# A change to a kernel

A Trainium2 kernel in raw Bass. Each change is traced through the code before it is run; then its result is given, and at the end why.

## The inputs

From the reference program:

~~~python
D_MODEL = 1024
BATCH = 1
SEQ = 1024
DEPTH = 1
N_META = 16
CHUNK = 128
Q_BLOCK = 128
PAD = CHUNK - N_META
D_SSD = 2 * D_MODEL
SSD_HEAD_DIM = 64
H_SSD = D_SSD // SSD_HEAD_DIM
SSD_GROUPS = 4
D_STATE = 128
CONV_K = 4
CONV_DIM = D_SSD + 2 * SSD_GROUPS * D_STATE
H_ATT = 16
ATT_HEAD_DIM = 64
D_ATT = H_ATT * ATT_HEAD_DIM
N_COLS = D_SSD + CONV_DIM + H_SSD + D_ATT + 3 * D_ATT + H_ATT + 2 * D_MODEL
EPS = 1e-6
PLE_DIM = 256
HEAD_DIM = 64
DIFF_HEADS = 4
DIFF_QK = 2 * HEAD_DIM
DIFF_V = 2 * HEAD_DIM
DIFF_WIDTH = DIFF_HEADS * DIFF_V
DIL_HEADS = 8
DIL_WIDTH = DIL_HEADS * HEAD_DIM
DIL_PATTERNS = ((128, 1), (512, 4), (2048, 16))
MIX_WIDTH = DIFF_WIDTH + DIL_WIDTH
NORM_EPS = 1e-6
MASK_VALUE = -1e30
IN_SPLIT_SIZES = (
    DIFF_HEADS * DIFF_QK,
    DIFF_HEADS * DIFF_QK,
    DIFF_WIDTH,
    DIL_WIDTH,
    DIL_WIDTH,
    DIL_WIDTH,
    MIX_WIDTH,
)
IN_WIDTH = sum(IN_SPLIT_SIZES)
_drawn_inputs = setup_inputs
def setup_inputs(seed=0):
    out = dict(first_inputs(seed))
    for name, value in second_inputs(seed + 1).items():
        if name != "x":
            out[name + "_2"] = value
    return out
def setup_inputs(seed=0):
    import zlib
    import numpy as np
    out = dict(_drawn_inputs(seed))
    spreads = {}
    factors = {'mix_norm_g_2': 6.635,
     'diff_q_norm_g_2': 8.0,
     'diff_k_norm_g_2': 8.0,
     'lambda_q1_2': 6.07,
     'lambda_k1_2': 4.399,
     'lambda_k2_2': 3.909,
     'diff_sub_norm_g_2': 8.0,
     'dil_q_norm_g_2': 8.0,
     'dil_k_norm_g_2': 8.0,
     'ple_norm_g_2': 8.0}
    for name, (base, spread) in spreads.items():
        noise = np.random.default_rng([zlib.crc32(name.encode()), seed]).standard_normal(out[name].shape)
        drawn = base * np.exp(spread * noise) if base else spread * noise
        out[name] = __import__('jax').numpy.asarray(drawn.astype(out[name].dtype))
    for name, factor in factors.items():
        out[name] = (out[name] * factor).astype(out[name].dtype)
    return out
~~~

## The kernel

This version passes the check below. Parts that the changes do not touch are left out, as marked.

~~~python
import concourse.bass as bass
from concourse import mybir
from contextlib import ExitStack
import math
F32 = mybir.dt.float32
F32R = mybir.dt.float32r
BF16 = mybir.dt.bfloat16
ALU = mybir.AluOpType
ACT = mybir.ActivationFunctionType
P = 128
D = 1024
T = 1024
META = 16
L = META + T
KT = D // P
CH = T // P
# ... lines 17 to 27 left out
def semaphore(nc, ctx, name):
    USED.append(ctx.enter_context(nc.semaphore(name)))
    return USED[-1]
# ... lines 31 to 40 left out
    def __init__(self, eng, sem, per=0, i=0):
        self.eng, self.sem, self.per, self.i, self.n = eng, sem, per, i, 0
# ... lines 43 to 50 left out
def gemm_k(nc, out, w_hi, w_lo, a_hi, a_lo, k, kk=KT):
    nc.tensor.matmul(out, w_hi[:, k], a_hi, start=(k == 0), stop=False)
    nc.tensor.matmul(out, w_hi[:, k], a_lo, start=False, stop=False)
    return nc.tensor.matmul(out, w_lo[:, k], a_hi, start=False, stop=(k == kk - 1))
def gemm(nc, out, w_hi, w_lo, a_hi, a_lo, kk=KT, first=True, final=True):
    for k in range(kk):
        nc.tensor.matmul(out, w_hi[:, k], a_hi(k), start=(k == 0 and first), stop=False)
        nc.tensor.matmul(out, w_hi[:, k], a_lo(k), start=False, stop=False)
        last = nc.tensor.matmul(out, w_lo[:, k], a_hi(k), start=False, stop=(k == kk - 1 and final))
    return last
# ... lines 61 to 63 left out
class Weights:
    def __init__(self, nc, ctx, name, raw_slots=4):
        self.nc, self.R = nc, raw_slots
        self.raw = ctx.enter_context(nc.sbuf_tensor(name + "_raw", [P, raw_slots, KT, P], F32))
        self.hi = ctx.enter_context(nc.sbuf_tensor(name + "_hi", [P, 2, KT, P], F32R))
        self.lo = ctx.enter_context(nc.sbuf_tensor(name + "_lo", [P, 2, KT, P], F32R))
# ... lines 70 to 75 left out
        self.used = s("_used")
# ... lines 77 to 80 left out
    def load(self, eng, i, per, n, src):
        eng.wait_ge(self.raw_free, i * per + n + 1)
        eng.dma_start(self.raw[:, n % self.R].rearrange("p k n -> p (k n)"), src).then_inc(self.loaded[n % self.R], 16)
# ... lines 84 to 94 left out
    def wait(self, eng, i, per, n):
        eng.wait_ge(self.ready, i * per + n + 1)
def norm_phase(nc, K, name, xT, cols, pieces, gain, u_hi, u_lo):
    C = cols
    with ExitStack() as ctx:
        sq = ctx.enter_context(nc.sbuf_tensor(name + "_sq", [P, 2, C], F32))
        rs = ctx.enter_context(nc.sbuf_tensor(name + "_rs", [P, C], F32))
# ... lines 102 to 104 left out
        squared, summed, rooted, inverted = s("_squared"), s("_summed"), s("_rooted"), s("_inverted")
        scaled, hi_ok, lo_ok = s("_scaled"), s("_hi"), s("_lo")
        block = ctx.enter_context(nc.Block())
        ps = K.psum
# ... lines 109 to 151 left out
        turned, copied = s("x_turned"), s("x_copied")
        ms = s("eps_set")
        block = ctx.enter_context(nc.Block())
        ps = K.psum
# ... lines 156 to 202 left out
        sb = lambda n, sh, dt=F32: ctx.enter_context(nc.sbuf_tensor(n, sh, dt))
# ... lines 204 to 217 left out
        w_in, w_split, proj, V, A, G, X, pemm, st = (s("dtf_" + n) for n in
            ["loaded", "wsplit", "projected", "dve", "act", "pool", "x", "pe", "stored"])
        block = ctx.enter_context(nc.Block())
        ps = K.psum
# ... lines 222 to 317 left out
                nc.vector.tensor_copy(sm[:, g, 2], B["sp"][:, :, h])
# ... lines 319 to 323 left out
        sb = lambda n, sh, dt=F32: ctx.enter_context(nc.sbuf_tensor(n, sh, dt))
        W = Weights(nc, ctx, "ws", 2)
# ... lines 326 to 336 left out
        par = sb("conv_par", [P, GROUPS, 38])
        s = lambda n: semaphore(nc, ctx, "s1_" + n)
        par_in, small_ok = s("par_in"), s("small_ok")
        proj_ok, raw_ok, conv_ok, silu_ok = s("proj"), s("raw"), s("conv"), s("silu")
# ... lines 341 to 344 left out
        h_ok, t_ok, y_ok, y1_ok = s("h"), s("t"), s("y"), s("y1")
        b_ok, exp_ok, xst_ok = s("btok"), s("exp"), s("xst")
        u_ok, sq_ok, norm_sum, rooted, yf_ok, stored = s("u"), s("sq"), s("normsum"), s("rooted"), s("yf"), s("stored")
        dchain = s("dve_chain")
        block = ctx.enter_context(nc.Block())
        ps = K.psum
        bank = lambda n, w=512: ps[:, 512 * n:512 * n + w]
        w_src = K.d["w_ssd"].rearrange("(g n) p k -> g n p k", g=GROUPS)
        y_dst = K.s["y"].rearrange("(g f) p t -> g f p t", g=GROUPS)
# ... lines 354 to 600 left out
        sb = lambda n, sh, dt=F32: ctx.enter_context(nc.sbuf_tensor(n, sh, dt))
        W = Weights(nc, ctx, "wo1", 4)
# ... lines 603 to 607 left out
        hi_ok, lo_ok, done, copied, stored = s("hi"), s("lo"), s("done"), s("copied"), [s("stored0"), s("stored1")]
        block = ctx.enter_context(nc.Block())
        ps = K.psum
# ... lines 611 to 668 left out
def run_passes(eng, n, one):
    with eng.Fori(0, n // 2 - 1) as i:
        one(i * 2, 0, True)
        one(i * 2 + 1, 1, True)
    one(n - 2, 0, True)
    one(n - 1, 1, False)
def fox_phase(nc, K, u_hi, u_lo):
    PAIRS = ATT_H // 2
    NB = 16
    step = [(b // 8, b % 8) for b in range(NB)]
    keys = lambda i: META + P * (i + 1)
    groups = [(b, k0, min(4, step[b][1] + 2 - k0)) for b in range(NB) for k0 in range(0, step[b][1] + 2, 4)]
    NG = len(groups)
    last_of = [max(x for x in range(NG) if groups[x][0] == b) for b in range(NB)]
    by_act = [x % 2 == 1 for x in range(NG)]
    n_act, n_dve = sum(by_act), NG - sum(by_act)
    units = [(0, a, b) for a, b in HALVES] + [(1, a, b) for a, b in THIRDS] + [(2, a, b) for a, b in THIRDS] + \
            [(3, a, b) for a, b in HALVES]
    NU, USES, PER = len(units), len(units) + 3, len(units) + 5
    items = [(u, k) for u in range(NU) for k in range(KT)] + [(NU + m, 0) for m in range(3)]
    share = lambda x: items[len(items) * x // NG:len(items) * (x + 1) // NG]
    with ExitStack() as ctx:
        sb = lambda n, sh, dt=F32: ctx.enter_context(nc.sbuf_tensor(n, sh, dt))
        W = Weights(nc, ctx, "wf", 2)
        qT, kT, vT, zT = sb("f_qT", [P, 2, T]), sb("f_kT", [P, 2, L]), sb("f_vT", [P, L]), sb("f_zT", [P, 2, T])
        vtok = sb("f_v", [P, 2, CH + 1, P])
        ncb = sb("f_decay", [P, 2, 2, L])
        S = sb("f_scores", [P, 3, L])
        pt = sb("f_pT", [P, 2, 4, P])
        otok = sb("f_o", [P, CH, P])
        yt = sb("f_y", [P, T])
        mx, nm, ls, rl = (sb(n, [P, 2, NB]) for n in ("f_max", "f_negmax", "f_sum", "f_rsum"))
        s = lambda n: semaphore(nc, ctx, "f_" + n)
        nc_in = [s("decay_in0"), s("decay_in1")]
        mm6, free6, carried = s("bank6_full"), s("bank6_free"), s("carried")
        qk_ok, ttr_ok, neg_ok, exp_ok = s("qk"), s("biased"), s("negmax"), s("exp")
        turned, copy_dve, copy_act, pv_ok = s("turned"), s("copy_dve"), s("copy_act"), s("pv")
        rl_ok, o_ok, z_ok, stored = s("rl"), s("o"), s("z"), s("stored")
        block = ctx.enter_context(nc.Block())
        ps = K.psum
        sbase = lambda i: 0 if i % 2 else 1536
        TB, FB, OB = 2560, 3072, 3584
        w_src = K.d["w_fox"].rearrange("(g n) p k -> g n p k", n=8)
        nc_src = K.s["nc"].rearrange("(g j) l -> g j l", j=4)
        def wait_copy(eng, p, x):
            if by_act[x]:
                eng.wait_ge(copy_act, p * n_act + x // 2 + 1)
            else:
                eng.wait_ge(copy_dve, p * n_dve + x // 2 + 1)
# ... lines 718 to 767 left out
            def turn(p, x):
                b, k0, n = groups[x]
                if k0 == 0:
                    pe.wait_ge(exp_ok, p * NB + b + 1)
                if x >= 1:
                    wait_copy(pe, p, x - 1)
                for m in range(n):
                    c = 0 if k0 + m == 0 else META + P * (k0 + m - 1)
                    last = nc.tensor.transpose(ps[:, TB + P * m:TB + P * (m + 1)], S[:, b % 3, c:c + P], K.ident[:, :])
                last.then_inc(turned, 1)
            def values(p, r, x):
                b, k0, n = groups[x]
                j, i = step[b]
                if k0 == 0:
                    pe.wait_ge(o_ok, p * NB + b + 1)
                wait_copy(pe, p, x)
                for m in range(n):
                    kb = k0 + m
                    rows, c = (META, CH) if kb == 0 else (P, kb - 1)
                    last = nc.tensor.matmul(ps[:, OB:OB + 64], pt[0:rows, x % 2, m], vtok[0:rows, r, c, 64 * j:64 * j + 64],
                                            start=(kb == 0), stop=(kb == i + 1))
                last.then_inc(pv_ok, 1)
# ... lines 790 to 817 left out
        def _(act):
# ... lines 819 to 832 left out
            def exps(p, r, b):
                n = keys(step[b][1])
                act.wait_ge(neg_ok, p * NB + b + 1)
                nc.scalar.activation(S[:, b % 3, 0:n], S[:, b % 3, 0:n], ACT.Exp, bias=nm[:, r, b:b + 1],
                                     accum_out=ls[:, r, b:b + 1]).then_inc(exp_ok, 1)
            def one(p, r, more):
# ... lines 839 to 857 left out
            def y_dst(p):
# ... lines 859 to 867 left out
        def _(dve):
# ... lines 869 to 872 left out
            def biased(p, r, b):
                j, i = step[b]
                n = keys(i)
                if b == 0:
                    dve.wait_ge(nc_in[r], p * 16 + 32 - 16 * r)
                dve.wait_ge(qk_ok, p * NB + b + 1)
                dve.wait_ge(turned, p * NG + last_of[b - 3] + 1 - (NG if b < 3 else 0) + NG)
                dve.sem_inc(carried, 1)
                nc.vector.tensor_tensor_reduce(out=S[:, b % 3, 0:n], in0=ps[:, sbase(i):sbase(i) + n], in1=ncb[:, r, j, 0:n],
                                               scale=0.125, scalar=-3e38, op0=ALU.add, op1=ALU.max,
                                               accum_out=mx[:, r, b:b + 1]).then_inc(ttr_ok, 1)
                dve.wait_ge(ttr_ok, p * NB + 2 * NB + b + 1)
                nc.vector.tensor_scalar(nm[:, r, b:b + 1], mx[:, r, b:b + 1], -1.0, None, ALU.mult).then_inc(neg_ok, 1)
            def one(p, r, more):
# ... lines 887 to 907 left out
            def output(p, r, b):
                j, i = step[b]
                dve.wait_ge(exp_ok, p * NB + b + 1)
                nc.vector.reciprocal(rl[:, r, b:b + 1], ls[:, r, b:b + 1]).then_inc(rl_ok, 1)
                dve.wait_ge(rl_ok, p * NB + b + 1)
                dve.wait_ge(pv_ok, p * NG + last_of[b] + 1)
                nc.vector.tensor_scalar(otok[:, i, 64 * j:64 * j + 64], ps[:, OB:OB + 64], rl[:, r, b:b + 1], None,
                                        ALU.mult).then_inc(o_ok, 1)
# ... lines 916 to 918 left out
def merge_phase(nc, K, u_hi, u_lo):
    with ExitStack() as ctx:
        sb = lambda n, sh, dt=F32: ctx.enter_context(nc.sbuf_tensor(n, sh, dt))
        W = Weights(nc, ctx, "wm", 3)
# ... lines 923 to 926 left out
        bias = sb("m_bias", [P, 2 * KT])
# ... lines 928 to 930 left out
        stored = [s("stored0"), s("stored1")]
        block = ctx.enter_context(nc.Block())
        ps = K.psum
        w_src = K.d["w_merge"].rearrange("(g n) p k -> g n p k", n=6)
        def store(act, f):
            act.wait_ge(m_ok, f + 1)
            act.dma_start(K.s["merged"][f], pssd[:, f % 2]).then_inc(stored[f % 2], 16)
            if f + 2 < KT:
                act.wait_ge(stored[f % 2], 16 * (f // 2 + 1))
                act.dma_start(pssd[:, f % 2], K.s["pssd"][f + 2]).then_inc(p_in[f % 2], 16)
# ... lines 941 to 1026 left out
def linear_phase(nc, K, name, src, w_src, dst, raw_slots=4):
    with ExitStack() as ctx:
        sb = lambda n, sh, dt=F32: ctx.enter_context(nc.sbuf_tensor(name + n, sh, dt))
        W = Weights(nc, ctx, name + "w", raw_slots)
# ... lines 1031 to 1035 left out
        ps = K.psum
# ... lines 1037 to 1066 left out
        def _(act):
# ... lines 1068 to 1070 left out
            for u in range(2 * KT):
                act.wait_ge(unit, u + 1)
                nc.scalar.activation(dst[:, u // 2, 512 * (u % 2):512 * (u % 2 + 1)], ps[:, 512 * (u % 8):512 * (u % 8 + 1)],
                                     ACT.Copy).then_inc(copied, 1)
# ... lines 1075 to 1079 left out
def residual_phase(nc, K, o, gain, xr):
    with ExitStack() as ctx:
        sb = lambda n, sh, dt=F32: ctx.enter_context(nc.sbuf_tensor(n, sh, dt))
        sq, rs = sb("r_sq", [P, 2, T]), sb("r_rs", [P, T])
        s = lambda n: semaphore(nc, ctx, "r_" + n)
        x_in, squared, summed, rooted, inv, scaled, added = (s(n) for n in ["xin", "squared", "summed", "rooted", "inv", "scaled", "added"])
        block = ctx.enter_context(nc.Block())
        ps = K.psum
# ... lines 1088 to 1091 left out
        def _(act):
            for k in range(KT):
                if k >= 2:
                    act.wait_ge(summed, k - 1)
                nc.scalar.activation(sq[:, k % 2], o[:, k], ACT.Square).then_inc(squared, 1)
            act.wait_ge(summed, KT)
            for h in range(2):
                nc.scalar.activation(rs[:, 512 * h:512 * (h + 1)], ps[:, 512 * h:512 * (h + 1)], ACT.Sqrt, scale=1.0 / D,
                                     bias=K.eps[:, 0:1]).then_inc(rooted, 1)
        @block.tensor
        def _(pe):
            for k in range(KT):
                pe.wait_ge(squared, k + 1)
                for h in range(2):
                    last = nc.tensor.matmul(ps[:, 512 * h:512 * (h + 1)], K.ones[:, :], sq[:, k % 2, 512 * h:512 * (h + 1)],
                                            start=(k == 0), stop=(k == KT - 1))
                last.then_inc(summed, 1)
        @block.vector
        def _(dve):
            dve.wait_ge(rooted, 2)
            nc.vector.reciprocal(rs[:, :], rs[:, :]).then_inc(inv, 1)
            dve.wait_ge(inv, 1)
            for k in range(KT):
                nc.vector.scalar_tensor_tensor(o[:, k], o[:, k], gain[:, k:k + 1], rs[:, :], ALU.mult, ALU.mult).then_inc(scaled, 1)
            dve.wait_ge(x_in, 16)
            for k in range(KT):
                dve.wait_ge(scaled, k + 1)
                nc.vector.tensor_tensor(xr[:, k], xr[:, k], o[:, k], ALU.add).then_inc(added, 1)
def mixer_phase(nc, K, name, dil, u_hi, u_lo):
    NPASS, NB, NI = 4, 16, 8
# ... lines 1122 to 1160 stand in the diff
            sp.dma_start(dist[:, :], K.d["dist"]).then_inc(par_in, 16)
            if dil:
# ... lines 1163 to 1171 stand in the diff
                for n in range(4):
                    W.split(pool, h, 4, n)
# ... lines 1174 to 1380 stand in the diff
        sb = lambda n, sh: ctx.enter_context(nc.sbuf_tensor("lam_" + n, sh, F32))
        v, pr, e, par = sb("v", [P, 4, 64]), sb("pr", [P, 2, 64]), sb("e", [P, 2]), sb("par", [P, 3])
        s = lambda n: semaphore(nc, ctx, "lam_" + n)
        v_in, V, A = s("in"), s("dve"), s("act")
        block = ctx.enter_context(nc.Block())
        @block.sync
        def _(sp):
            sp.dma_start(v[:, :, :].rearrange("p a b -> p (a b)"), K.d["lambdas"].to_broadcast([P, 256])).then_inc(v_in, 16)
            sp.dma_start(par[:, :], K.d["par_diff"]).then_inc(v_in, 16)
        @block.scalar
        def _(act):
            act.wait_ge(V, 2)
            nc.scalar.activation(e[:, :], e[:, :], ACT.Exp).then_inc(A, 1)
        @block.vector
        def _(dve):
            ch = Chain(dve, V)
            dve.wait_ge(v_in, 32)
            vv = v[:, :, :].rearrange("p (a b) n -> p a b n", b=2)
# ... lines 1399 to 1401 left out
            ch.link(nc.vector.tensor_tensor(K.neglam[:, :], e[:, 1:2], e[:, 0:1], ALU.subtract))
            ch.link(nc.vector.tensor_scalar(K.neglam[:, :], K.neglam[:, :], -LAM0, None, ALU.add))
            ch.link(nc.vector.tensor_scalar(K.outgain[:, :], par[:, 2:3], 1.0 - LAM0, None, ALU.mult))
def add_phase(nc, K, xr, o):
    with ExitStack() as ctx:
        added = semaphore(nc, ctx, "added2")
        block = ctx.enter_context(nc.Block())
        @block.vector
        def _(dve):
            for k in range(KT):
                nc.vector.tensor_tensor(xr[:, k], xr[:, k], o[:, k], ALU.add).then_inc(added, 1)
def final_phase(nc, K, u_hi, u_lo, xr):
    with ExitStack() as ctx:
        sb = lambda n, sh, dt=F32: ctx.enter_context(nc.sbuf_tensor("g_" + n, sh, dt))
        W = Weights(nc, ctx, "gw", 4)
        p_in = sb("p", [P, CH, 2 * P])
        pT, p_hi, p_lo = sb("pT", [P, 2, T]), sb("p_hi", [P, 2, T], F32R), sb("p_lo", [P, 2, T], F32R)
        pw, pw_hi, pw_lo = sb("pw", [P, KT, 2 * P]), sb("pw_hi", [P, KT, 2, P], F32R), sb("pw_lo", [P, KT, 2, P], F32R)
        gate = sb("gate", [P, T])
        ot = sb("out", [P, 2, CH, P])
        s = lambda n: semaphore(nc, ctx, "g_" + n)
        in_p, in_w, pturn, p_ok, p_hi_ok, p_lo_ok, w_hi_ok, w_lo_ok = (s(n) for n in
            ["in_p", "in_w", "pturn", "p_ok", "p_hi", "p_lo", "w_hi", "w_lo"])
        gate_mm, ple_mm, sig_ok, prod_ok, sum_ok, turned, copied = (s(n) for n in
            ["gate_mm", "ple_mm", "sig", "prod", "sum", "turned", "copied"])
        stored = [s("stored0"), s("stored1")]
        block = ctx.enter_context(nc.Block())
        ps = K.psum
# ... lines 1430 to 1462 left out
        def _(pe):
# ... lines 1464 to 1472 left out
            def turn(f):
                pe.wait_ge(sum_ok, f + 1)
                for h in range(2):
                    if f >= 1:
                        pe.wait_ge(copied, 2 * f + h - 1)
                    for m in range(4):
                        last = nc.tensor.transpose(ps[:, 2048 + 512 * h + P * m:2048 + 512 * h + P * (m + 1)],
                                                   xr[:, f, 512 * h + P * m:512 * h + P * (m + 1)], K.ident[:, :])
                    last.then_inc(turned, 1)
# ... lines 1482 to 1529 left out
def program(nc, d, s):
    K = Kernel(d, s)
    with ExitStack() as top:
        sb = lambda n, sh, dt=F32: top.enter_context(nc.sbuf_tensor(n, sh, dt))
        K.psum = top.enter_context(nc.psum_tensor("psum", [P, 4096], F32))
        K.ident, K.tri, K.ones = sb("ident", [P, P]), sb("tri", [P, P]), sb("ones", [P, P])
        K.identb, K.maskb = sb("identb", [P, P], BF16), sb("maskb", [P, P], BF16)
        K.eps = sb("eps", [P, 1])
        K.mask = sb("mask", [P, P])
        K.pairs = sb("pairs", [P, P])
        K.neglam, K.outgain = sb("neglam", [P, 1]), sb("outgain", [P, 1])
        K.gains = sb("gains", [P, 4 * KT])
        with ExitStack() as one:
            sb1 = lambda n, sh, dt=F32: one.enter_context(nc.sbuf_tensor(n, sh, dt))
            u_hi, u_lo = sb1("u_hi", [P, KT, L], F32R), sb1("u_lo", [P, KT, L], F32R)
# ... lines 1545 to 1597 left out
def kernel(**inputs):
# ... lines 1599 to 1602 left out
    I = {k: np.asarray(v) for k, v in inputs.items()}
    g = lambda n: I[n][0]
    A = {}
# ... lines 1606 to 1640 left out
    dist = np.abs(np.arange(P)[:, None] + (T - P) - np.arange(2 * T - P)[None, :])
# ... lines 1642 to 1650 left out
    for n, a in A.items():
        a = np.ascontiguousarray(a)
        arrays["in_" + n] = a
        ins[n] = (nc.dram_tensor("in_" + n, a.shape, mb.dt.from_np(a.dtype), kind="ExternalInput").ap())
    ins["out"] = nc.dram_tensor("out_0", (1, T, D), F32, kind="ExternalOutput").ap()
# ... lines 1656 to 1664 left out
~~~

## The check

Each version is built for the chip and then run in the instruction-level simulator with its race detector on. The run must end, and the outputs must be finite and agree with the reference within bounds. A version can fail by a data race, a semaphore race, a deadlock, NaN or inf, wrong values, a read of memory that it has not written, or a refusal by the build. The simulator fills memory that was never written with NaN and refuses most reads of bytes that still belong to an earlier tile. The race detector takes semaphore waits and drains, with what follows from them, as order. Queue order serves between TensorE's matmuls and transposes, except in the row-tile case below; on another engine it does not order a compute instruction's write after an earlier compute instruction's read, whatever the distance. It also counts as data races, when nothing orders them, two engines on one PSUM bank and 32-partition quadrant, reads included; two matmuls from different row tiles of one tiling mode into one bank and quadrant; and two Pool instructions in which different Q7 cores both read or both write the same 16 partitions, the cores being counted from each operand's start partition. A wait on an engine's compute instruction covers its earlier compute instructions. Most reads of SBUF or PSUM bytes last written under another tensor's name are refused, padding included.

## Change 1, to the kernel above

~~~diff
--- before.py
+++ after.py
@@ -1122,39 +1122,57 @@
     step = [(b // 8, b % 8) for b in range(NB)] if dil else [(b % 2, b // 2) for b in range(NB)]
     LEN = 2 * T - P
     NT = NB if dil else NI
+    SPR = NB // NT
+    NS = 3 if dil else 4
     VW = 64 if dil else P
+    NG = 2 * NT
+    by_act = [x % 2 == 1 or not dil for x in range(NG)]
+    n_act, n_dve = sum(by_act), NG - sum(by_act)
+    units = [(t, 512 * h, 512 * (h + 1)) for t in range(4) for h in range(2)]
+    NU, USES, PER = len(units), len(units) + 2, len(units) + 4
+    SUMS = 10
+    items = []
+    for u in range(NU):
+        items += [(u, k) for k in range(4)] + ([(SUMS + u - 1, 0)] if 1 <= u <= 4 else []) + [(u, k) for k in range(4, KT)]
+    items += [(NU, 0), (NU + 1, 0)]
+    TAIL = 9
+    body, tail = items[:-TAIL], items[-TAIL:]
+    share = lambda x: body[len(body) * x // NG:len(body) * (x + 1) // NG]
     with ExitStack() as ctx:
         sb = lambda n, sh, dt=F32: ctx.enter_context(nc.sbuf_tensor(name + n, sh, dt))
         W = Weights(nc, ctx, name + "w", 2)
-        qk, vT, zT = sb("_qk", [P, 2, T]), sb("_vT", [P, T]), sb("_zT", [P, T])
-        vtok = sb("_v", [P, CH, P])
+        qk = sb("_qk", [P, 2, 2, T])
+        vT, zT = sb("_vT", [P, T]), sb("_zT", [P, 2, T])
+        vtok = sb("_v", [P, 2, CH, P])
         dist = sb("_dist", [P, LEN])
         count = sb("_count", [P, LEN]) if dil else None
-        bias = sb("_bias", [P, 2 if dil else 1, LEN])
-        slopes = sb("_slopes", [P, 8])
-        par = sb("_par", [P, 3])
-        S = sb("_scores", [P, 4, T])
-        sq, rs = S[:, 0:2], S[:, 2:4]
+        bias = sb("_bias", [P, LEN])
+        slopes, par = sb("_slopes", [P, 8]), sb("_par", [P, 3])
+        S = sb("_scores", [P, NS, T])
+        sq = sb("_sq", [P, 2, 512])
         pt = sb("_pT", [P, 2, 4, P])
         otok = sb("_o", [P, CH, P])
         osq = sb("_osq", [P, P])
-        yt = vT
-        mx, nm, ls, rl = (sb(n, [P, NB]) for n in ("_max", "_negmax", "_sum", "_rsum"))
-        oss, ors = sb("_oss", [P, NI]), sb("_ors", [P, NI])
-        s = lambda n: semaphore(nc, ctx, name + n)
-        par_in, proj, proj_ok, squared, summed, rooted, inv, qk_ready = (s("_" + n) for n in
-            ["par", "proj", "proj_ok", "squared", "summed", "rooted", "inv", "qk_ready"])
-        vturn, v_ok, bias_ok, qk_ok, ttr_ok, neg_ok, exp_ok, carried = (s("_" + n) for n in
-            ["vturn", "v_ok", "bias_ok", "qk_ok", "ttr", "neg", "exp", "carried"])
-        turned, pt0, pt1, pv_ok, rl_ok, part_ok, w_ok, o_ok, ss_ok, or_ok, on_ok, oturn, y_ok, stored = (s("_" + n) for n in
-            ["turned", "pt0", "pt1", "pv", "rl", "part", "w", "o", "ss", "or", "on", "oturn", "y", "stored"])
+        mx, nm, ls, rl = (sb(n, [P, 2, NB]) for n in ("_max", "_negmax", "_sum", "_rsum"))
+        oss = sb("_oss", [P, NI])
+        s = lambda n: semaphore(nc, ctx, name + "_" + n)
+        par_in, mm6, free6, squared, summed, logged, rooted, normed = (s(n) for n in
+            ["par", "bank6_full", "bank6_free", "squared", "summed", "logged", "rooted", "normed"])
+        bias_ok, qk_ok, ttr_ok, neg_ok, exp_ok, carried = (s(n) for n in ["bias", "qk", "biased", "negmax", "exp", "carried"])
+        turned, copy_act, copy_dve, pv_ok, rl_ok, part_ok, w_ok, o_ok, ss_ok, on_ok, z_ok = (s(n) for n in
+            ["turned", "copy_act", "copy_dve", "pv", "rl", "part", "w", "o", "ss", "on", "z"])
+        stored = [s("stored0"), s("stored1")]
         block = ctx.enter_context(nc.Block())
         ps = K.psum
+        TB, SB, FB, OB = 2048, 2560, 3072, 3584
         w_src = (K.d["w_dil"] if dil else K.d["w_diff"]).rearrange("(g n) p k -> g n p k", g=NPASS)
         tile0 = 4 if dil else 0
-        y_dst = K.s["mix"]
-        units = [(t, 512 * h, 512 * (h + 1)) for t in range(4) for h in range(2)]
         n_par = 4 if dil else 3
+        def wait_copy(eng, p, x):
+            if by_act[x]:
+                eng.wait_ge(copy_act, p * n_act + sum(by_act[:x]) + 1)
+            else:
+                eng.wait_ge(copy_dve, p * n_dve + x - sum(by_act[:x]) + 1)
         @block.sync
         def _(sp):
             W.credits_raw(sp)
@@ -1163,9 +1181,18 @@
                 sp.dma_start(count[:, :], K.d["count"]).then_inc(par_in, 16)
             sp.dma_start(slopes[:, :], K.d["slopes_dil"] if dil else K.d["slopes_diff"]).then_inc(par_in, 16)
             sp.dma_start(par[:, :], K.d["par_dil"] if dil else K.d["par_diff"]).then_inc(par_in, 16)
-            with sp.Fori(0, NPASS) as h:
+            def store(p):
+                sp.wait_ge(free6, p * PER + PER + (USES if p + 1 < NPASS else 0) + 3)
+                sp.dma_start(K.s["mix"][tile0 + p], zT[:, p % 2]).then_inc(stored[p % 2], 16)
+            for p in range(NPASS):
                 for n in range(4):
-                    W.load(sp, h, 4, n, w_src[h, n])
+                    if n == 2 and p >= 2:
+                        store(p - 2)
+                    W.load(sp, p, 4, n, w_src[p, n])
+            store(NPASS - 2)
+            store(NPASS - 1)
+            for r in range(2):
+                sp.wait_ge(stored[r], 16 * NPASS // 2 + 16)
         @block.gpsimd
         def _(pool):
             with pool.Fori(0, NPASS) as h:
@@ -1174,207 +1201,268 @@
         @block.tensor
         def _(pe):
             W.credits_used(pe)
-            with pe.Fori(0, NPASS) as h:
-                pe.wait_ge(y_ok, h * 2 + 2)
-                for u, (t, a, b) in enumerate(units):
-                    if u % 2 == 0:
-                        W.wait(pe, h, 4, t)
-                    if u >= 4:
-                        pe.wait_ge(proj_ok, h * 8 + u - 3)
-                    gemm(nc, ps[:, 512 * (u % 4):512 * (u % 4 + 1)], W.hi[:, t % 2], W.lo[:, t % 2],
-                         lambda k: u_hi[:, k, a:b], lambda k: u_lo[:, k, a:b]).then_inc(proj, 1)
-                    if u % 2 == 1:
-                        pe.wait_ge(proj, h * 8 + u + 1)
-                        pe.sem_inc(W.used, 1)
-                    if u in (3, 5):
-                        m = (u - 3) // 2
-                        pe.wait_ge(squared, h * 2 + m + 1)
-                        for f in range(2):
-                            last = nc.tensor.matmul(ps[:, 2048 + 1024 * m + 512 * f:2048 + 1024 * m + 512 * (f + 1)], K.pairs[:, :],
-                                                    sq[:, m, 512 * f:512 * (f + 1)], start=True, stop=True)
-                        last.then_inc(summed, 1)
-                pe.wait_ge(proj_ok, h * 8 + 6)
-                pe.wait_ge(rooted, h * 2 + 2)
-                for c in range(CH):
-                    last = nc.tensor.transpose(ps[:, 2048 + P * c:2048 + P * (c + 1)], vT[:, P * c:P * (c + 1)], K.ident[:, :])
-                last.then_inc(vturn, 1)
-                pe.wait_ge(proj_ok, h * 8 + 8)
-                pe.wait_ge(qk_ready, h * 2 + 2)
-                def scores(b):
-                    j, i = step[b]
-                    if b >= 2:
-                        pe.wait_ge(ttr_ok, h * NB + b - 1)
-                    for f in range(2):
-                        last = nc.tensor.matmul(ps[:, 1024 * (b % 2) + 512 * f:1024 * (b % 2) + 512 * (f + 1)],
-                                                qk[64 * j:64 * j + 64, 0, P * i:P * (i + 1)],
-                                                qk[64 * j:64 * j + 64, 1, 512 * f:512 * (f + 1)], start=True, stop=True)
-                    last.then_inc(qk_ok, 1)
-                def turn(r, g):
-                    x = 2 * r + g
-                    slot = r % 4 if dil else 2 * r % 4
-                    if g == 0:
-                        pe.wait_ge(exp_ok if dil else w_ok, h * NT + r + 1)
-                    if r >= 1:
-                        pe.wait_ge(pt1 if g else pt0, h * NT + r)
+            def project(p, r, item):
+                u, k = item
+                if u >= SUMS:
+                    n = u - SUMS
+                    pe.wait_ge(logged, p * 4 + n + 1)
+                    pe.wait_ge(squared, p * 4 + n + 1)
+                    nc.tensor.matmul(ps[:, SB:SB + 512], K.pairs[:, :], sq[:, n % 2], start=True, stop=True).then_inc(summed, 1)
+                    return
+                if k == 0:
+                    pe.wait_ge(free6, p * PER + u + 1)
+                if u < NU:
+                    t, a, b = units[u]
+                    if k == 0 and u % 2 == 0:
+                        W.wait(pe, p, 4, t)
+                    last = gemm_k(nc, ps[:, FB:FB + b - a], W.hi[:, t % 2], W.lo[:, t % 2], u_hi[:, k, a:b], u_lo[:, k, a:b], k)
+                    if k == KT - 1:
+                        last.then_inc(mm6, 1)
+                else:
                     for m in range(4):
-                        last = nc.tensor.transpose(ps[:, 2048 + 512 * g + P * m:2048 + 512 * g + P * (m + 1)],
-                                                   S[:, slot, 512 * g + P * m:512 * g + P * (m + 1)], K.ident[:, :])
-                    last.then_inc(turned, 1)
-                def values(r, g):
-                    j = step[r][0] if dil else 0
-                    if g == 0 and r >= 1:
-                        pe.wait_ge(o_ok, h * NT + r)
-                    pe.wait_ge(pt1 if g else pt0, h * NT + r + 1)
+                        c = 4 * (u - NU) + m
+                        last = nc.tensor.transpose(ps[:, FB + P * m:FB + P * (m + 1)], vT[:, P * c:P * (c + 1)], K.ident[:, :])
+                    last.then_inc(mm6, 1)
+            def scores(p, r, b):
+                j, i = step[b]
+                pe.wait_ge(ttr_ok, p * NB + b + 1)
+                if b == 0:
+                    pe.wait_ge(normed, p * 4 + 4)
+                for f in range(2):
+                    last = nc.tensor.matmul(ps[:, 1024 * (b % 2) + 512 * f:1024 * (b % 2) + 512 * (f + 1)],
+                                            qk[64 * j:64 * j + 64, r, 0, P * i:P * (i + 1)],
+                                            qk[64 * j:64 * j + 64, r, 1, 512 * f:512 * (f + 1)], start=True, stop=True)
+                last.then_inc(qk_ok, 1)
+            def turn(p, x):
+                rd, g = x // 2, x % 2
+                if g == 0:
+                    pe.wait_ge(exp_ok if dil else w_ok, p * NT + rd + 1)
+                if x >= 1:
+                    wait_copy(pe, p, x - 1)
+                for m in range(4):
+                    last = nc.tensor.transpose(ps[:, TB + P * m:TB + P * (m + 1)],
+                                               S[:, rd * SPR % NS, 512 * g + P * m:512 * g + P * (m + 1)], K.ident[:, :])
+                last.then_inc(turned, 1)
+            def values(p, r, x):
+                rd, g = x // 2, x % 2
+                j = step[rd][0] if dil else 0
+                if g == 0:
+                    pe.wait_ge(o_ok, p * NT + rd + 1)
+                wait_copy(pe, p, x)
+                for m in range(4):
+                    last = nc.tensor.matmul(ps[:, OB:OB + VW], pt[:, x % 2, m], vtok[:, r, 4 * g + m, 64 * j:64 * j + VW],
+                                            start=(g == 0 and m == 0), stop=(g == 1 and m == 3))
+                last.then_inc(pv_ok, 1)
+            def one(p, r, more):
+                for x in range(NG):
+                    turn(p, x)
+                    if x % 2 == 0:
+                        for b in range(x // 2 * SPR + 2, x // 2 * SPR + 2 + SPR):
+                            if b < NB:
+                                scores(p, r, b)
+                    if more:
+                        for item in share(x):
+                            project(p + 1, 1 - r, item)
+                    if x >= 1:
+                        values(p, r, x - 1)
+                values(p, r, NG - 1)
+                if more:
+                    scores(p + 1, 1 - r, 0)
+                    scores(p + 1, 1 - r, 1)
+                    for item in tail:
+                        project(p + 1, 1 - r, item)
+                if dil:
+                    pe.wait_ge(o_ok, p * NT + NT + 1)
+                else:
+                    pe.wait_ge(on_ok, p + 1)
+                for hf in range(2):
+                    pe.wait_ge(free6, p * PER + PER + (USES if more else 0) + hf + 1)
                     for m in range(4):
-                        last = nc.tensor.matmul(ps[:, 3072:3072 + VW], pt[:, g, m], vtok[:, 4 * g + m, 64 * j:64 * j + VW],
-                                                start=(g == 0 and m == 0), stop=(g == 1 and m == 3))
-                    last.then_inc(pv_ok, 1)
-                scores(0)
-                scores(1)
-                pe.wait_ge(v_ok, h + 1)
-                for r in range(NT):
-                    nxt = [r + 2] if dil else [2 * r + 2, 2 * r + 3]
-                    turn(r, 0)
-                    turn(r, 1)
-                    if nxt[0] < NB:
-                        scores(nxt[0])
-                    values(r, 0)
-                    if len(nxt) > 1 and nxt[1] < NB:
-                        scores(nxt[1])
-                    values(r, 1)
-                for hf in range(2):
-                    pe.wait_ge(o_ok if dil else on_ok, h * NT + NT if dil else h + 1)
-                    for m in range(4):
-                        last = nc.tensor.transpose(ps[:, 512 * hf + P * m:512 * hf + P * (m + 1)], otok[:, 4 * hf + m], K.ident[:, :])
-                    last.then_inc(oturn, 1)
+                        last = nc.tensor.transpose(ps[:, FB + P * m:FB + P * (m + 1)], otok[:, 4 * hf + m], K.ident[:, :])
+                    last.then_inc(mm6, 1)
+            for item in items:
+                project(0, 0, item)
+            scores(0, 0, 0)
+            scores(0, 0, 1)
+            pe.wait_ge(free6, USES + 1)
+            pe.sem_inc(mm6, 2)
+            run_passes(pe, NPASS, one)
         @block.scalar
         def _(act):
-            with act.Fori(0, NPASS) as h:
-                for u, (t, a, b) in enumerate(units):
-                    if u == 4:
-                        act.wait_ge(stored, h * 16 + 16)
-                    act.wait_ge(proj, h * 8 + u + 1)
-                    dst = [qk[:, 0, a:b], qk[:, 1, a:b], vT[:, a:b], zT[:, a:b]][t]
-                    nc.scalar.activation(dst, ps[:, 512 * (u % 4):512 * (u % 4 + 1)], ACT.Silu if t == 3 else ACT.Copy).then_inc(proj_ok, 1)
-                    if u in (1, 3):
-                        m = u // 2
-                        act.wait_ge(proj_ok, h * 8 + u + 1)
-                        nc.scalar.activation(sq[:, m], qk[:, m], ACT.Square).then_inc(squared, 1)
-                    if u == 5:
-                        for m in range(2):
-                            act.wait_ge(summed, h * 2 + m + 1)
-                            nc.scalar.activation(rs[:, m], ps[:, 2048 + 1024 * m:3072 + 1024 * m], ACT.Sqrt, scale=1.0 / 64,
-                                                 bias=K.eps[:, 0:1]).then_inc(rooted, 1)
-                act.wait_ge(vturn, h + 1)
-                nc.scalar.activation(vtok[:, :, :].rearrange("p c n -> p (c n)"), ps[:, 2048:3072], ACT.Copy).then_inc(v_ok, 1)
-                def exps(b):
-                    act.wait_ge(neg_ok, h * NB + b + 1)
-                    nc.scalar.activation(S[:, b % 4], S[:, b % 4], ACT.Exp, bias=nm[:, b:b + 1],
-                                         accum_out=ls[:, b:b + 1]).then_inc(exp_ok, 1)
-                def copy(r, g):
-                    act.wait_ge(turned, h * 2 * NT + 2 * r + g + 1)
-                    if r >= 1:
-                        act.wait_ge(pv_ok, h * 2 * NT + 2 * r - 1 + g)
-                    nc.scalar.activation(pt[:, g].rearrange("p m n -> p (m n)"), ps[:, 2048 + 512 * g:2048 + 512 * (g + 1)],
-                                         ACT.Copy).then_inc(pt1 if g else pt0, 1)
-                exps(0)
-                exps(1)
-                for r in range(NT):
-                    if not dil:
-                        copy(r, 0)
-                    copy(r, 1)
-                    for b in ([r + 2] if dil else [2 * r + 2, 2 * r + 3]):
-                        if b < NB:
-                            exps(b)
-                    if not dil:
-                        act.wait_ge(o_ok, h * NT + r + 1)
-                        nc.scalar.activation(osq[:, :], otok[:, r], ACT.Square, accum_out=oss[:, r:r + 1]).then_inc(ss_ok, 1)
-                        act.wait_ge(ss_ok, h * (NT + 1) + r + 1)
+            act.sem_inc(free6, 1)
+            act.sem_inc(logged, 1)
+            def serve(p, r, item):
+                u, k = item
+                if u >= SUMS:
+                    n = u - SUMS
+                    act.wait_ge(summed, p * 4 + n + 1)
+                    nc.scalar.activation(sq[:, n % 2], ps[:, SB:SB + 512], ACT.Ln, scale=1.0 / 64, bias=K.eps[:, 0:1]).then_inc(logged, 1)
+                    act.wait_ge(logged, p * 4 + n + 2)
+                    nc.scalar.activation(sq[:, n % 2], sq[:, n % 2], ACT.Exp, scale=-0.5).then_inc(rooted, 1)
+                elif u >= NU:
+                    act.wait_ge(mm6, p * PER + u + 1)
+                    c = 4 * (u - NU)
+                    nc.scalar.activation(vtok[:, r, c:c + 4].rearrange("p c n -> p (c n)"), ps[:, FB:FB + 512], ACT.Copy).then_inc(free6, 1)
+                elif k == KT - 1:
+                    act.wait_ge(mm6, p * PER + u + 1)
+                    t, a, b = units[u]
+                    if u % 2 == 1:
+                        act.sem_inc(W.used, 1)
+                    if u < 4:
+                        act.wait_ge(normed, p * 4 + u - 2 + 1 + 2)
+                        nc.scalar.activation(sq[:, u % 2], ps[:, FB:FB + 512], ACT.Square).then_inc(squared, 1)
+                    if u == 6:
+                        act.wait_ge(stored[r], p * 8 - 8 * r + 16)
+                    dst = [qk[:, r, 0, a:b], qk[:, r, 1, a:b], vT[:, a:b], zT[:, r, a:b]][t]
+                    nc.scalar.activation(dst, ps[:, FB:FB + 512], ACT.Copy).then_inc(free6, 1)
+            def exps(p, r, b):
+                act.wait_ge(neg_ok, p * NB + b + 1)
+                nc.scalar.activation(S[:, b % NS], S[:, b % NS], ACT.Exp, bias=nm[:, r, b:b + 1],
+                                     accum_out=ls[:, r, b:b + 1]).then_inc(exp_ok, 1)
+            def output_squares(p, rd):
+                act.wait_ge(o_ok, p * NT + rd + 2)
+                nc.scalar.activation(osq[:, :], otok[:, rd], ACT.Square, accum_out=oss[:, rd:rd + 1]).then_inc(ss_ok, 1)
+                act.wait_ge(ss_ok, p * (NT + 2) + rd + 1)
+            def one(p, r, more):
+                for x in range(NG):
+                    if by_act[x]:
+                        act.wait_ge(turned, p * NG + x + 1)
+                        if x >= 2:
+                            act.wait_ge(pv_ok, p * NG + x - 1)
+                        nc.scalar.activation(pt[:, x % 2].rearrange("p m n -> p (m n)"), ps[:, TB:TB + 512], ACT.Copy).then_inc(copy_act, 1)
+                    if x % 2 == 0:
+                        for b in range(x // 2 * SPR + 2, x // 2 * SPR + 2 + SPR):
+                            if b < NB:
+                                exps(p, r, b)
+                    elif not dil and x >= 3:
+                        output_squares(p, x // 2 - 1)
+                    if more:
+                        for item in share(x):
+                            serve(p + 1, 1 - r, item)
+                if more:
+                    exps(p + 1, 1 - r, 0)
+                    exps(p + 1, 1 - r, 1)
                 if not dil:
-                    nc.scalar.activation(oss[:, :], oss[:, :], ACT.Sqrt, scale=1.0 / P, bias=K.eps[:, 0:1]).then_inc(ss_ok, 1)
-                act.wait_ge(y_ok, h * 2 + 4)
-                act.dma_start(y_dst[tile0:tile0 + 4][h], yt[:, :]).then_inc(stored, 16)
-            act.wait_ge(stored, 16 * NPASS + 16)
+                    output_squares(p, NT - 1)
+                    nc.scalar.activation(oss[:, :], oss[:, :], ACT.Ln, scale=1.0 / P, bias=K.eps[:, 0:1]).then_inc(ss_ok, 1)
+                    act.wait_ge(ss_ok, p * (NT + 2) + NT + 1)
+                    nc.scalar.activation(oss[:, :], oss[:, :], ACT.Exp, scale=-0.5).then_inc(ss_ok, 1)
+                if more:
+                    for item in tail:
+                        serve(p + 1, 1 - r, item)
+                act.wait_ge(free6, p * PER + PER + (USES if more else 0) + 1)
+                nc.scalar.activation(zT[:, r], zT[:, r], ACT.Silu).then_inc(z_ok, 1)
+            for item in items:
+                serve(0, 0, item)
+            act.wait_ge(free6, USES + 1)
+            act.sem_inc(free6, 2)
+            exps(0, 0, 0)
+            exps(0, 0, 1)
+            run_passes(act, NPASS, one)
         @block.vector
         def _(dve):
-            dve.sem_inc(y_ok, 2)
-            dve.sem_inc(stored, 16)
+            dve.sem_inc(ttr_ok, 2)
+            dve.sem_inc(normed, 2)
+            dve.sem_inc(o_ok, 1)
+            for r in range(2):
+                dve.sem_inc(stored[r], 16)
             dve.wait_ge(par_in, 16 * n_par)
             stt, tt = nc.vector.scalar_tensor_tensor, nc.vector.tensor_tensor
-            with dve.Fori(0, NPASS) as h:
-                for m in range(2 if dil else 1):
+            def norm(p, r, item):
+                u, k = item
+                if u >= SUMS:
+                    n = u - SUMS
+                    t, a, b = units[n]
+                    dve.wait_ge(rooted, p * 4 + n + 1)
+                    stt(qk[:, r, t, a:b], qk[:, r, t, a:b], par[:, t:t + 1], sq[:, n % 2], ALU.mult, ALU.mult).then_inc(normed, 1)
+            def biased(p, r, b):
+                j, i = step[b]
+                if b == 0 or (dil and b == 8):
+                    at = slopes[:, bass.ds(p * 2 + j if dil else p, 1)]
+                    dve.wait_ge(ttr_ok, p * NB + b + 2)
                     if dil:
-                        stt(bias[:, m], dist[:, :], slopes.rearrange("p (h m) -> p h m", m=2)[:, h, m:m + 1], count[:, :],
-                            ALU.mult, ALU.add).then_inc(bias_ok, 1)
+                        stt(bias[:, :], dist[:, :], at, count[:, :], ALU.mult, ALU.add).then_inc(bias_ok, 1)
                     else:
-                        nc.vector.tensor_scalar(bias[:, m], dist[:, :], slopes[:, bass.ds(h, 1)], None, ALU.mult).then_inc(bias_ok, 1)
-                for m in range(2):
-                    dve.wait_ge(rooted, h * 2 + m + 1)
-                    nc.vector.reciprocal(rs[:, m], rs[:, m]).then_inc(inv, 1)
-                    dve.wait_ge(inv, h * 2 + m + 1)
-                    dve.wait_ge(squared, h * 2 + m + 1)
-                    stt(qk[:, m], qk[:, m], par[:, m:m + 1], rs[:, m], ALU.mult, ALU.mult).then_inc(qk_ready, 1)
-                dve.wait_ge(bias_ok, h + 1 if not dil else h * 2 + 2)
-                def biased(b):
-                    j, i = step[b]
-                    dve.wait_ge(qk_ok, h * NB + b + 1)
-                    if b >= 4:
-                        r = b - 4 if dil else b // 2 - 2
-                        dve.wait_ge(turned, h * 2 * NT + 2 * r + 2)
+                        nc.vector.tensor_scalar(bias[:, :], dist[:, :], at, None, ALU.mult).then_inc(bias_ok, 1)
+                    dve.wait_ge(bias_ok, p * 2 + j + 1 if dil else p + 1)
+                dve.wait_ge(qk_ok, p * NB + b + 1)
+                if b >= NS:
+                    rd = (b - NS) // SPR
+                    dve.wait_ge(turned, p * NG + 2 * rd + 2)
+                dve.sem_inc(carried, 1)
+                o = T - P - P * i
+                nc.vector.tensor_tensor_reduce(out=S[:, b % NS], in0=ps[:, 1024 * (b % 2):1024 * (b % 2 + 1)],
+                                               in1=bias[:, o:o + T], scale=0.125, scalar=-3e38,
+                                               op0=ALU.add, op1=ALU.max, accum_out=mx[:, r, b:b + 1]).then_inc(ttr_ok, 1)
+                dve.wait_ge(ttr_ok, p * NB + b + 3)
+                nc.vector.tensor_scalar(nm[:, r, b:b + 1], mx[:, r, b:b + 1], -1.0, None, ALU.mult).then_inc(neg_ok, 1)
+            def inverse(p, r, b):
+                dve.wait_ge(exp_ok, p * NB + b + 1)
+                nc.vector.reciprocal(rl[:, r, b:b + 1], ls[:, r, b:b + 1]).then_inc(rl_ok, 1)
+            def mix(p, r, rd):
+                b = 2 * rd
+                inverse(p, r, b)
+                inverse(p, r, b + 1)
+                dve.wait_ge(rl_ok, p * NB + b + 2)
+                nc.vector.tensor_scalar(S[:, (b + 1) % 4], S[:, (b + 1) % 4], rl[:, r, b + 1:b + 2], K.neglam[:, 0:1],
+                                        ALU.mult, ALU.mult).then_inc(part_ok, 1)
+                dve.wait_ge(part_ok, p * NT + rd + 1)
+                stt(S[:, b % 4], S[:, b % 4], rl[:, r, b:b + 1], S[:, (b + 1) % 4], ALU.mult, ALU.add).then_inc(w_ok, 1)
+            def output(p, r, rd):
+                if dil:
+                    j, i = step[rd]
+                    inverse(p, r, rd)
+                    dve.wait_ge(rl_ok, p * NB + rd + 1)
+                    dve.wait_ge(pv_ok, p * NG + 2 * rd + 2)
+                    nc.vector.tensor_scalar(otok[:, i, 64 * j:64 * j + 64], ps[:, OB:OB + 64], rl[:, r, rd:rd + 1], None,
+                                            ALU.mult).then_inc(o_ok, 1)
+                else:
+                    dve.wait_ge(pv_ok, p * NG + 2 * rd + 2)
                     dve.sem_inc(carried, 1)
-                    o = T - P - P * i
-                    nc.vector.tensor_tensor_reduce(out=S[:, b % 4], in0=ps[:, 1024 * (b % 2):1024 * (b % 2 + 1)],
-                                                   in1=bias[:, j if dil else 0, o:o + T], scale=0.125, scalar=-3e38,
-                                                   op0=ALU.add, op1=ALU.max, accum_out=mx[:, b:b + 1]).then_inc(ttr_ok, 1)
-                    dve.wait_ge(ttr_ok, h * NB + b + 1)
-                    nc.vector.tensor_scalar(nm[:, b:b + 1], mx[:, b:b + 1], -1.0, None, ALU.mult).then_inc(neg_ok, 1)
-                def inverse(b):
-                    dve.wait_ge(exp_ok, h * NB + b + 1)
-                    nc.vector.reciprocal(rl[:, b:b + 1], ls[:, b:b + 1]).then_inc(rl_ok, 1)
-                def mix(r):
-                    b = 2 * r
-                    inverse(b)
-                    inverse(b + 1)
-                    dve.wait_ge(rl_ok, h * NB + b + 2)
-                    nc.vector.tensor_scalar(S[:, (b + 1) % 4], S[:, (b + 1) % 4], rl[:, b + 1:b + 2], K.neglam[:, 0:1],
-                                            ALU.mult, ALU.mult).then_inc(part_ok, 1)
-                    dve.wait_ge(part_ok, h * NT + r + 1)
-                    stt(S[:, b % 4], S[:, b % 4], rl[:, b:b + 1], S[:, (b + 1) % 4], ALU.mult, ALU.add).then_inc(w_ok, 1)
-                biased(0)
-                biased(1)
-                for r in range(NT):
-                    j, i = step[r] if dil else (0, r)
-                    if dil:
-                        dve.wait_ge(turned, h * 2 * NT + 2 * r + 1)
-                        if r >= 1:
-                            dve.wait_ge(pv_ok, h * 2 * NT + 2 * r - 1)
-                        nc.vector.tensor_copy(pt[:, 0].rearrange("p m n -> p (m n)"), ps[:, 2048:2560]).then_inc(pt0, 1)
-                    else:
-                        mix(r)
-                    for b in ([r + 2] if dil else [2 * r + 2, 2 * r + 3]):
-                        if b < NB:
-                            biased(b)
-                    if dil:
-                        inverse(r)
-                        dve.wait_ge(rl_ok, h * NB + r + 1)
-                        dve.wait_ge(pv_ok, h * 2 * NT + 2 * r + 2)
-                        nc.vector.tensor_scalar(otok[:, i, 64 * j:64 * j + 64], ps[:, 3072:3136], rl[:, r:r + 1], None,
-                                                ALU.mult).then_inc(o_ok, 1)
-                    else:
-                        dve.wait_ge(pv_ok, h * 2 * NT + 2 * r + 2)
-                        nc.vector.tensor_copy(otok[:, i], ps[:, 3072:3072 + P]).then_inc(o_ok, 1)
+                    nc.vector.tensor_copy(otok[:, rd], ps[:, OB:OB + P]).then_inc(o_ok, 1)
+            def one(p, r, more):
+                for x in range(NG):
+                    rd = x // 2
+                    if not by_act[x]:
+                        dve.wait_ge(turned, p * NG + x + 1)
+                        if x >= 2:
+                            dve.wait_ge(pv_ok, p * NG + x - 1)
+                        nc.vector.tensor_copy(pt[:, x % 2].rearrange("p m n -> p (m n)"), ps[:, TB:TB + 512]).then_inc(copy_dve, 1)
+                    if x % 2 == 0:
+                        for b in range(rd * SPR + 2, rd * SPR + 2 + SPR):
+                            if b < NB:
+                                biased(p, r, b)
+                        if rd >= 1:
+                            output(p, r, rd - 1)
+                    elif not dil and rd + 1 < NT:
+                        mix(p, r, rd + 1)
+                    if more and x >= 1:
+                        for item in share(x - 1):
+                            norm(p + 1, 1 - r, item)
+                output(p, r, NT - 1)
+                if more:
+                    biased(p + 1, 1 - r, 0)
+                    biased(p + 1, 1 - r, 1)
+                    if not dil:
+                        mix(p + 1, 1 - r, 0)
                 if not dil:
-                    dve.wait_ge(ss_ok, h * (NT + 1) + NT + 1)
-                    nc.vector.reciprocal(ors[:, :], oss[:, :]).then_inc(or_ok, 1)
-                    dve.wait_ge(or_ok, h + 1)
-                    tt(otok[:, :, :], otok[:, :, :], ors[:, :].unsqueeze(2).to_broadcast([P, NI, P]), ALU.mult).then_inc(on_ok, 1)
+                    dve.wait_ge(ss_ok, p * (NT + 2) + NT + 2)
+                    tt(otok[:, :, :], otok[:, :, :], oss[:, :].unsqueeze(2).to_broadcast([P, NI, P]), ALU.mult).then_inc(on_ok, 1)
+                dve.wait_ge(z_ok, p + 1)
                 for hf in range(2):
                     c = slice(512 * hf, 512 * (hf + 1))
-                    dve.wait_ge(oturn, h * 2 + hf + 1)
+                    dve.wait_ge(mm6, p * PER + PER + (USES if more else 0) + hf + 1)
                     if dil:
-                        tt(yt[:, c], ps[:, c], zT[:, c], ALU.mult).then_inc(y_ok, 1)
+                        tt(zT[:, r, c], ps[:, FB:FB + 512], zT[:, r, c], ALU.mult).then_inc(free6, 1)
                     else:
-                        stt(yt[:, c], ps[:, c], K.outgain[:, 0:1], zT[:, c], ALU.mult, ALU.mult).then_inc(y_ok, 1)
+                        stt(zT[:, r, c], ps[:, FB:FB + 512], K.outgain[:, 0:1], zT[:, r, c], ALU.mult, ALU.mult).then_inc(free6, 1)
+            for item in items:
+                norm(0, 0, item)
+            biased(0, 0, 0)
+            biased(0, 0, 1)
+            if not dil:
+                mix(0, 0, 0)
+            run_passes(dve, NPASS, one)
 def lambda_phase(nc, K):
     LAM0 = 0.8 - 0.6 * math.exp(0.0)
     with ExitStack() as ctx:
~~~

### Trace

1. Hunks in order.
 - Setup: adds NS, NG, by_act, sums items (SUMS=10) and a 9-item tail. qk, zT, vtok and the statistics mx, nm, ls and rl become double-buffered by r, bias single. Banks: scores 0-3, TB 4, SB 5, FB 6, OB 7.
 - Sync: loads run in a Python loop; `store(p)` moves here, with `stored[0]` and `stored[1]`.
 - Tensor: `project`, `scores`, `turn`, `values`, `one`, driven by `run_passes`.
 - Scalar: `serve`, `exps`, `output_squares`; the Sqrt becomes Ln then Exp; it increments `W.used`.
 - Vector: credits on ttr_ok 2, normed 2, o_ok 1, stored 16; `norm`, `biased`, `mix`, `output`.

2. Space. For dil, per partition: qk 16384, vT 4096, zT 8192, vtok 8192, dist, count and bias 7680 each, slopes and par 44, S 12288, sq, pt and otok 4096 each, osq 512, statistics 544, which is 85580. Weights add 24576 (110156). The caller's lines are left out; with u_hi and u_lo at T columns (65536), a resident xr (32768) and 3212 of constants, the sum is 211672 against about 212,800. It fits on that assumption; the true residents cannot be read.

3. Bank 6 counters. Is `free6` consistent with `mm6`? Pass 0 starts at 1 and ten uses give 11. `act.sem_inc(free6, 2)` gives 13, and `pe.sem_inc(mm6, 2)` gives 12. Pass 1 use 0 waits for free6 12+0+1=13, and ten uses bring 23. The output transposes of pass 0 wait for 23 and 24; vector waits for mm6 23 and 24 and raises free6 to 25. Pass 2 starts at 24+0+1=25. At the end, p=3 waits for 49, which pass 2's outputs reached, and `store(3)` waits for 51. Scalar and vector increments alternate through mm6, so no wait can be met by a wrong increment. The counts agree.

4. Stores. `stored[r]` starts at 16. Scalar's wait for p=2 is 16-0+16=32, met by `store(0)`, which sync issues between loads (2,1) and (2,2) after free6 25. Pass 1 loads are all queued earlier, so pass 0 can end and give 25. The final wait is 48 on each. No cycle.

5. Sum chain. There are 70 items and a body of 61, with sums at indices 12, 21, 30 and 39. Sum n waits for logged p*4+n+1; the credit is 1, so Ln of n-1 has read SB. `squared` p*4+n+1 covers sq. The Ln overwrites sq after `summed`, and Exp waits for logged p*4+n+2. The next Square into sq waits for normed p*4+u+1; with credit 2 that is p*4+u-1 norms, so n=u-2 is complete. That slot is protected. Vector's lag of one share skips only share(NG-1), which holds no sums.

6. The norm's consumer. Does `scores` wait for all four norms? The lines are `pe.wait_ge(normed, p * 4 + 4)` and `dve.sem_inc(normed, 2)`. After four norms of pass p the count is 2+4*(p+1)=p*4+6. The wait for p*4+4 is therefore met after norms n=0 and n=1, the two halves of t=0. Norms n=2 and n=3 write `qk[:, r, 1, 0:512]` and `qk[:, r, 1, 512:1024]`, which `scores` reads as `qk[64 * j:64 * j + 64, r, 1, 512 * f:512 * (f + 1)]`.

7. Does another chain order those two writes in pass 0?
 - The `ttr_ok` waits for b=0 and b=1 are 1 and 2, met by the credit of 2.
 - Tensor's free6 waits come from scalar alone here. Scalar's waits on vector while it serves the items of pass 0 are `normed` for u=0..3, at most 0+3+1=4, hence norm 1 at most, and `stored[r]` 16, a credit raised before any norm.
 - `summed`, `logged`, `squared` and `rooted` run toward vector, not back from it.
 - The weights come from Pool, and no printed wait of Pool's concerns a norm; the bodies of the Weights helpers are left out.
 Nothing printed orders norms 2 and 3 before `scores(0, 0, 0)`. They may well finish earlier in time, because u=4 to u=9 still run, but the race detector takes waits as order, and a wait for 4 covers only the increment to 4. This is a read after write without order, vector against tensor, on SBUF.

8. Is it the same in later passes? `scores(p + 1, 1 - r, 0)` waits for ttr_ok (p+1)*16+1, that is 15 reductions of pass p. In dil, the last sum (index 39) is in share 20 and its norm at vector's x=21; the reduction for b=14 comes at x=24, after it. So later passes are covered, and the fault is in the first pass of each mixer call.

9. Scores and softmax. `scores` b waits for b-1 further reductions in the pass, so the bank pair was read. In dil the row tile changes at b=8, after reduction 6 on that pair; in the other form j equals the pair's parity. S slots: dil b=3 waits for turned 2 of the pass; at b=0 of the next pass, the last output has waited for every pv_ok. Those close.

10. Bias and transposes. Bias is rewritten at b=0 (dil also b=8) after ttr_ok p*NB+b+2, which is every earlier reduction. TB is guarded by `wait_copy(pe, p, x - 1)`, pt by `pv_ok`, OB by `o_ok` with credit 1. vtok for pass 0 is covered by tensor's wait for free6 11.

11. Other scalar and vector chains. `ss_ok` counts NT squares plus Ln and Exp, NT+2, as waited. The zT Silu waits for free6 after the copies, and vector waits for `z_ok`. For non-dil act at x=3, o_ok 2 follows values(1), which tensor issues at x=2, so no cycle appears. Operands are legal: Pool has no PSUM operand, and each matmul output fits one 2 KiB bank, as the Trainium skill's PSUM page demands.

12. Weighing. The one certain fault is the wait that forgets the credit of 2: both k halves of pass 0 are read without order against their scaling. Values would probably be right in time, and the detector would object first. The space total is a minor second risk. The forecast is a data race on `qk`.

Verdict before the run: it fails with a data race (chance of passing: 6 in 100).

### Result

The version failed with a data race.

~~~text
RaceCondition: Single-core race (core 0)
READ(md_qk) without proper synchronization with prior op WRITE(md_qk) which is DVE instruction #1744, but this READ is only synchronized with DVE instructions through #1743.
Prior Instruction I-13233 : DVE TensorScalarPtr wait:S[md_rooted]>=3 out=[dt.float32@md_qk_set+1024:[[4096, 128], [1, 512]]] in=[dt.float32@md_qk_set+1024:[[4096, 128], [1, 512]], dt.float32@md_par_set+1:[[3, 128], [1, 1]], dt.float32@md_sq_set:[[1024, 128], [1, 512]]] op0=AluOpType.mult reverse0=False op1=AluOpType.mult reverse1=False apply_transpose=False is_tensor_scalar_addr=False is_scalar_tensor_tensor=True is_tensor_tensor_scan=False negate_second_output=False  update:S[md_normed]++1
Current Instruction I-10958 :  PE Matmult wait:S[md_normed]>=4 out=[dt.float32@psum_set:[[4096, 128], [1, 512]]] in=[dt.float32@md_qk_set+1024:[[4096, 64], [1, 512]], dt.float32@md_qk_set:[[4096, 64], [1, 128]]] start_tensor_calc=True stop_tensor_calc=True tile_size=(64, 128) tile_position=(0, 0) 
~~~

## Trying a fix

Steps 6 and 7 found it: norm n=2, which waits for md_rooted 3, writes md_qk at offset 1024 as DVE instruction 1744. The PE Matmult's md_normed wait of 4 covers DVE only through 1743. The wait must count the credit of 2: p * 4 + 6.

~~~diff
--- before.py
+++ after.py
@@ -1228,5 +1228,5 @@
                 pe.wait_ge(ttr_ok, p * NB + b + 1)
                 if b == 0:
-                    pe.wait_ge(normed, p * 4 + 4)
+                    pe.wait_ge(normed, p * 4 + 6)
                 for f in range(2):
                     last = nc.tensor.matmul(ps[:, 1024 * (b % 2) + 512 * f:1024 * (b % 2) + 512 * (f + 1)],
~~~

The credit of 2 plus four norms of pass p makes exactly p * 4 + 6, so both key halves are covered before score 0. All norms of a pass come before its first reduction on the vector engine and need nothing from its scores, so no cycle arises. The other credits on ttr_ok, o_ok, logged and free6 are counted in their waits. No space is added. The risk left is a second fault that the first one hid, in left-out helpers or in the values. Chance of passing: 77 in 100.

The patched version passed the check.

The run confirms that the one-line patch clears the race and that no second fault hid behind it; the patched version was not run on a chip. The patch cures the fault and adds no more order than needed, since the first scores read both scaled key halves. It gives up no part of the change. The code shows no other printed wait that leaves out a credit.

## Why change 1 failed

The deciding rule is the check's: semaphore waits and what follows from them make order, and a credit raises the count without standing for any write. Before the change `qk_ready` had no credit, so `pe.wait_ge(qk_ready, h * 2 + 2)` covered both scalings. On a chip the engines also synchronise only through semaphores, as the Trainium skill's architecture page says, so the read is unprotected there too. The projections still queued on TensorE make the bad timing improbable; harm on a chip was not run.

The trace in hindsight. The forecast was right, for the right cause. Steps 6 and 7 decided it and hold. Step 2's total rests on assumed residents in left-out lines; this build reached the race check, so the doubt about space is settled. Step 7 leaves the left-out Weights helpers aside, and the message confirms that they supply no order. Step 8's claim that later passes are covered is not shown by the failing run, which names only the pass 0 pair. The clean bank 6, store and softmax chains of steps 3, 4, 9 and 10 agree with the pass of the patched version, whose only difference is the wait.

To carry over. Where a change starts a semaphore with a credit, recompute every wait on that semaphore with the credit included, and test the first pass, where later chains do not yet cover a short wait.
